# A change to a kernel

A Trainium2 kernel in Tile for eight cores. Each change is traced through the code before it is run; then its result is given, and at the end why.

## The inputs

From the reference program:

~~~python
D_MODEL = 1024
BATCH = 1
SEQ = 512
DEPTH = 2
CHUNK = 64
N_MEM = 256
D_MIX = D_MODEL
D_A = D_MIX // 2
D_B = D_MIX - D_A
HGRN_KDIM = 128
HGRN_HEADS = D_A // HGRN_KDIM
HGRN_VDIM = D_A // HGRN_HEADS
POOL_WINDOWS = (2, 4, 8, 16)
POOL_GROUPS = len(POOL_WINDOWS)
POOL_CH = D_B // POOL_GROUPS
D_IN = 4 * D_A + D_B
D_FF = ((8 * D_MODEL // 3) + 127) // 128 * 128
XA_HEADS = 4
XA_HEAD_DIM = D_MODEL // XA_HEADS
EPS = 1e-6
kernel_name = 'hymba_hgrn2_pool_macaron_memxattn'
_drawn_inputs = setup_float32
def setup_float32(seed: int = 0) -> dict:
    key = jax.random.key(0)
    ks = jax.random.split(key, 24)
    f32 = jnp.float32
    def nrm(k, shape, scale):
        return jax.random.normal(k, shape, f32) * scale
    def gain(k, shape):
        return 1.0 + 0.1 * jax.random.normal(k, shape, f32)
    L, D, F = DEPTH, D_MODEL, D_FF
    return {
        'x': nrm(ks[0], (BATCH, SEQ, D), 1.0),
        'mem': nrm(ks[1], (BATCH, N_MEM, D), 1.0),
        'ffn1_norm': gain(ks[2], (L, D)),
        'ffn1_w1': nrm(ks[3], (L, D, F), D ** -0.5),
        'ffn1_w3': nrm(ks[4], (L, D, F), D ** -0.5),
        'ffn1_w2': nrm(ks[5], (L, F, D), F ** -0.5),
        'mix_norm': gain(ks[6], (L, D)),
        'w_in': nrm(ks[7], (L, D, D_IN), D ** -0.5),
        'lb_logits': nrm(ks[8], (L, D_A), 1.0),
        'hgrn_norm': gain(ks[9], (L, D_A)),
        'pool_w': nrm(ks[10], (L, POOL_GROUPS, POOL_CH, POOL_CH), POOL_CH ** -0.5),
        'pool_scale': gain(ks[11], (L, D_B)),
        'w_out': nrm(ks[12], (L, D_MIX, D), D_MIX ** -0.5),
        'xa_norm': gain(ks[13], (L, D)),
        'mem_norm': gain(ks[14], (L, D)),
        'xa_wq': nrm(ks[15], (L, D, D), D ** -0.5),
        'xa_wkv': nrm(ks[16], (L, D, 2 * D), D ** -0.5),
        'xa_wo': nrm(ks[17], (L, D, D), D ** -0.5),
        'ffn2_norm': gain(ks[18], (L, D)),
        'ffn2_w1': nrm(ks[19], (L, D, F), D ** -0.5),
        'ffn2_w3': nrm(ks[20], (L, D, F), D ** -0.5),
        'ffn2_w2': nrm(ks[21], (L, F, D), F ** -0.5),
        'final_norm': gain(ks[22], (D,)),
    }
def setup_float32(seed=0):
    import zlib
    import numpy as np
    out = dict(_drawn_inputs(seed))
    spreads = {}
    factors = {'xa_norm': 4.622, 'mem_norm': 3.164}
    for name, (base, spread) in spreads.items():
        noise = np.random.default_rng([zlib.crc32(name.encode()), seed]).standard_normal(out[name].shape)
        drawn = base * np.exp(spread * noise) if base else spread * noise
        out[name] = __import__('jax').numpy.asarray(drawn.astype(out[name].dtype))
    for name, factor in factors.items():
        out[name] = (out[name] * factor).astype(out[name].dtype)
    return out
def setup_inputs():
    return {k: jnp.asarray(v).astype(jnp.bfloat16) for k, v in setup_float32(0).items()}
~~~

## The kernel

This version passes the check below.

~~~python
from contextlib import ExitStack
import numpy as np
import ml_dtypes
import concourse.bass as bass
from concourse import mybir
BF = mybir.dt.bfloat16
FH = mybir.dt.float16
I32 = mybir.dt.int32
F32 = mybir.dt.float32
ACTF = mybir.ActivationFunctionType
ALU = mybir.AluOpType
AX = mybir.AxisListType
GR = [list(range(8))]
CORES = ("core_a", "core_b", "hbm")
L = 2
EPS = 1e-6
TH = 256
TL = 32
FT = [(0, 128), (128, 128), (256, 96)]
def input_shard_spec():
    return {
        "ffn1_w1": (None, None, CORES),
        "ffn1_w3": (None, None, CORES),
        "ffn1_w2": (None, CORES, None),
        "ffn2_w1": (None, None, CORES),
        "ffn2_w3": (None, None, CORES),
        "ffn2_w2": (None, CORES, None),
    }
def _consts():
    s = np.arange(128)[:, None] % 32
    t = np.arange(32)[None, :]
    masks = np.zeros((128, 6, 32), np.float32)
    masks[:, 0] = s == t
    for j in range(5):
        masks[:, j + 1] = ((s >> (j + 1)) == (t >> (j + 1))) & (((s >> j) & 1) == 0) & (((t >> j) & 1) == 1)
    s = np.arange(128)[:, None]
    t = np.arange(128)[None, :]
    pool = np.zeros((4, 128, 3, 128), np.float32)
    for g, w in enumerate((2, 4, 8, 16)):
        d = t - s
        inside = (d >= 0) & (d < w)
        pool[g, :, 0] = inside / np.minimum(t + 1, w) - (s == t)
        pool[g, :, 1] = inside / w - (s == t)
        d = t + 128 - s
        pool[g, :, 2] = ((d >= 0) & (d < w)) / w
    cst = np.zeros((128, 5, 128), np.float32)
    cst[:, 0] = np.eye(128)
    cst[:, 1] = 1.0 / 1024
    cst[:, 2] = 1.0 / 128
    b = ml_dtypes.bfloat16
    rest = EPS
    for i in range(3):
        cst[i, 3] = np.float32(b(rest))
        rest -= float(b(rest))
        cst[i, 4] = 1.0
    return masks.astype(b), pool.astype(b), cst.astype(b)
class Emitter:
    def __init__(self):
        self.t = 0.0
        self.threads = []
        self.dma_t = 0.0
        self.pieces = []
        self.gate = None
        self.cur = None
        self.done = {}
    def add(self, gen, prio, at=0.0):
        self.threads.append([at, 1, prio, gen])
    def feed(self, lead):
        first = True
        while self.pieces and self.dma_t < self.t + lead and self.free(self.pieces[0]):
            self.one(first)
            first = False
    def free(self, p):
        return all(self.done.get(k, 0) >= n for k, n in p[3])
    def finish(self, key):
        self.done[key] = self.done.get(key, 0) + 1
    def one(self, gated):
        assert self.free(self.pieces[0]), self.pieces[0][2:]
        fn, dur, _, _ = self.pieces.pop(0)
        fn(self.gate if gated else None)
        self.dma_t = max(self.dma_t, self.t) + dur
    def need(self, label):
        last = max([i for i, p in enumerate(self.pieces) if p[2] == label], default=-1)
        for _ in range(last + 1):
            self.one(False)
    def run(self, lead):
        while self.threads:
            nxt = min(self.threads, key=lambda x: (x[0], x[1], x[2]))
            light = [x for x in self.threads if x[1] == 2 and x[0] <= self.t + 0.05]
            ready = [x for x in self.threads if x[1] != 2 and x[0] <= self.t + 0.05]
            if light:
                th = min(light, key=lambda x: (x[0], x[2]))
            elif ready:
                th = min(ready, key=lambda x: (x[1], x is not self.cur, x[2], x[0]))
            else:
                th = nxt
            if th[1] != 2:
                if th[0] > self.t + 0.8:
                    self.idle(th[0] - self.t - 0.5)
                self.t = max(self.t, th[0])
            self.feed(lead)
            alone = th[1] == 2
            if not alone:
                self.cur = th
            try:
                pe, lat, cls = next(th[3])
            except StopIteration:
                self.threads.remove(th)
                continue
            if alone:
                th[0] += lat
                if pe:
                    self.t = max(self.t, th[0] - lat) + pe
                    th[0] = self.t + lat
            else:
                self.t += pe
                th[0] = self.t + lat
            th[1] = cls
def kernel(tc, ins, outs):
    nc = tc.nc
    out = outs[0]
    ET = mybir.EngineType
    masks_np, pool_np, cst_np = _consts()
    masks_d = nc.inline_tensor(masks_np, name="hgrn_masks")
    pool_d = nc.inline_tensor(pool_np, name="pool_bands")
    cst_d = nc.inline_tensor(cst_np, name="cst_mats")
    with ExitStack() as es:
        P1 = es.enter_context(tc.sbuf_pool(name="p1", bufs=1))
        WF = es.enter_context(tc.sbuf_pool(name="wf", bufs=2))
        WM = es.enter_context(tc.sbuf_pool(name="wm", bufs=1))
        WO = es.enter_context(tc.sbuf_pool(name="wo", bufs=2))
        WK = es.enter_context(tc.sbuf_pool(name="wk", bufs=1))
        HGs = [es.enter_context(tc.sbuf_pool(name="hg%d" % h, bufs=1)) for h in range(2)]
        SCs = [es.enter_context(tc.sbuf_pool(name="sc%d" % h, bufs=3)) for h in range(2)]
        LVs = [es.enter_context(tc.sbuf_pool(name="lv%d" % h, bufs=3)) for h in range(2)]
        SP_ = es.enter_context(tc.sbuf_pool(name="sp", bufs=3))
        PS = es.enter_context(tc.psum_pool(name="ps", bufs=7))
        PW = es.enter_context(tc.psum_pool(name="pw", bufs=1))
        def big(h):
            return PS.tile([128, 512], F32, name="big", tag="ps")
        def sm(h, shape=(128, 256), dt=F32):
            return PS.tile(list(shape), dt, name="sm", tag="ps")
        E = Emitter()
        def mm(*a, **k):
            E.gate = nc.tensor.matmul(*a, **k)
            return E.gate
        warm = PW.tile([128, 512], F32, name="warm")
        wsrc = P1.tile([128, 256], BF, name="wsrc")
        nc.vector.memset(wsrc[:], 1.0)
        def keep_warm(idle):
            for _ in range(int(idle / 0.16)):
                nc.tensor.matmul(warm[:, 0:256], lhsT=wsrc[:, 0:128], rhs=wsrc[:], start=True, stop=True)
        E.idle = keep_warm
        pid = nc.sync.partition_id()
        head = pid // 2
        par = pid % 2
        hbuf = [[P1.tile([128, 8, 4, TL], FH, name="hb%d%d" % (h, i)) for i in range(2)] for h in range(2)]
        rbuf = [[P1.tile([128, 8, 128], FH, name="rb%d%d" % (h, i)) for i in range(2)] for h in range(2)]
        mbuf = [P1.tile([128, 8, 128], FH, name="mb%d" % h) for h in range(2)]
        SM = [P1.tile([128, 8, 256], FH, name="scm%d" % i) for i in range(4)]
        OM = [P1.tile([128, 8, 256], FH, name="oum%d" % i) for i in range(4)]
        X = [P1.tile([128, 8, TL], F32, name="x%d" % h) for h in range(2)]
        memn = P1.tile([128, 2, 1024], FH, name="memn")
        memT = P1.tile([128, 8, 256], FH, name="memT")
        fins = [memn[:].rearrange("p m (r d) -> p (m r) d", r=4), memT[:]]
        shared = fins + [t[:] for t in hbuf[0] + hbuf[1] + rbuf[0] + rbuf[1] + mbuf + SM + OM]
        cc = es.enter_context(tc.collective(replica_groups=GR, shared_outs=shared, sems=56))
        sems = list(cc.sems)
        es.enter_context(tc.manual_schedule(engines={ET.PE, ET.DVE, ET.Activation, ET.Pool, ET.SP}))
        def gather_many(dsts, srcs, gap):
            rv = sems.pop(0)
            n = 0
            for d, sr in zip(dsts, srcs):
                n += cc.remote_dma_broadcast_einops(d, sr, remote_sem=rv, repeat="R p f -> S p R f")
                E.dma_t = max(E.dma_t, E.t) + 1.456
                yield 0.0, gap, 0
            cc.wait_inc(rv, n, acquire=list(dsts))
        def exchange(dst, src, mode, dur=1.456):
            rv = sems.pop(0)
            if mode == "ag":
                i = cc.remote_dma_broadcast_einops(dst, src, remote_sem=rv, repeat="R p f -> S p R f")
            else:
                i = cc.remote_dma_broadcast_einops(dst, src, remote_sem=rv, rearrange="R p S f -> S p R f")
            cc.wait_inc(rv, i, acquire=[dst])
            E.dma_t = max(E.dma_t, E.t) + dur
        cst = P1.tile([128, 5, 128], BF, name="cst")
        gin = P1.tile([128, 128], BF, name="gin")
        gin2 = P1.tile([128, 128], BF, name="gin2")
        G = P1.tile([128, 128], F32, name="G")
        G2 = P1.tile([128, 128], F32, name="G2")
        F67 = [P1.tile([128, 2, 128], FH, name="f67%d" % h) for h in range(2)]
        for h in range(2):
            nc.gpsimd.memset(F67[h][:], 0.0)
        masks = P1.tile([128, 6, 32], BF, name="masks")
        bands = P1.tile([128, 3, 128], BF, name="bands")
        pw = P1.tile([128, L, 128], BF, name="pw")
        xin = WF.tile([64, 1024], BF, name="xin", tag="w2")
        mem_t = WF.tile([128, 2, 1024], BF, name="mem_t", tag="w1")
        msq = WF.tile([128, 1024], FH, name="msq", tag="w3")
        nc.vector.memset(gin[:], 0.0)
        nc.vector.memset(gin2[:], 0.0)
        for h in range(2):
            nc.sync.dma_start(out=xin[h * 32:(h + 1) * 32, :], in_=ins["x"][0, bass.ds(pid * 32 + h * 256, 32), :])
        nc.scalar.dma_start(out=cst[:], in_=cst_d[:, :, :])
        gcol = {}
        nc.scalar.dma_start(out=gin[0:16, :], in_=ins["ffn1_norm"][:, :].rearrange("l (k p) -> (l k) p", p=128))
        for l in range(L):
            gcol["ffn1_norm", l] = (G, l * 8)
        nc.sync.dma_start(out=mem_t[:], in_=ins["mem"][0].rearrange("(m p) d -> p m d", p=128))
        identb = cst[:, 0, :]
        ones_d = cst[:, 1, :]
        eps_l, eps_r = cst[0:3, 3, :], cst[0:3, 4, 0:TL]
        idh = P1.tile([128, 128], FH, name="idh")
        nc.vector.tensor_copy(idh[:], identb)
        ident = idh[:]
        def small_loads():
            r = 0
            for nm in ("mix_norm", "xa_norm", "mem_norm", "ffn2_norm"):
                nc.scalar.dma_start(out=gin2[r:r + 16, :], in_=ins[nm][:, :].rearrange("l (k p) -> (l k) p", p=128))
                for l in range(L):
                    gcol[nm, l] = (G2, r + l * 8)
                r += 16
            nc.scalar.dma_start(out=gin2[r:r + 8, :], in_=ins["final_norm"][:].rearrange("(k p) -> k p", p=128))
            gcol["final_norm", 0] = (G2, r)
            r += 8
            for nm in ("lb_logits", "hgrn_norm", "pool_scale"):
                nc.sync.dma_start(out=gin2[r:r + 2, :], in_=ins[nm][:, bass.ds(head * 128, 128)])
                for l in range(L):
                    gcol[nm, l] = (G2, r + l)
                r += 2
        def small_loads2():
            nc.sync.dma_start(out=masks[:], in_=masks_d[:, :, :])
            nc.sync.dma_start(out=bands[:], in_=pool_d[bass.ds(head, 1), :, :, :].rearrange("a p b c -> (a p) b c"))
            for l in range(L):
                nc.sync.dma_start(out=pw[:, l, :], in_=ins["pool_w"][l, bass.ds(head, 1), :, :].rearrange("a p b -> (a p) b"))
        def gain(nm, l):
            t, c = gcol[nm, l]
            return t[:, c:c + 8]
        def gscal(nm, l, k=0, n=1):
            t, c = gcol[nm, l]
            return t[:, c + k:c + k + n]
        W = {}
        def piece(label, dur, emit, after=()):
            def fn(gate):
                d = emit()
                if gate is not None:
                    tc.add_manual_dep(d.ins, gate.ins.name, mybir.DependencyInfo(mybir.DependencyClass.Sync, mybir.DependencyReason.DATA), reason="weight pacing")
            E.pieces.append((fn, dur, label, after))
        def get(label, make):
            if label not in W:
                W[label] = make()
            return W[label]
        def plan_ffn(pre, l):
            key = (pre, l)
            after = [((pre, 0), 2)] if l else []
            def make():
                return {"w1": WF.tile([128, 8, 352], BF, name="w1"), "w3": WF.tile([128, 8, 352], BF, name="w3"),
                        "w2": WF.tile([128, 3, 1024], BF, name="w2")}
            for n in ("w1", "w3"):
                for j in range(3):
                    k0, k1 = ((0, 3), (3, 6), (6, 8))[j]
                    def emit(n=n, k0=k0, k1=k1):
                        t = get(key, make)[n]
                        return nc.sync.dma_start(out=t[:, k0:k1, :], in_=ins[pre + "_" + n][l][k0 * 128:k1 * 128, :].rearrange("(k p) n -> p k n", p=128))
                    piece(key, 0.273 * (k1 - k0), emit, after)
            for j in range(3):
                def emit(j=j):
                    t = get(key, make)["w2"]
                    fm = FT[j][1]
                    return nc.sync.dma_start(out=t[0:fm, j, :], in_=ins[pre + "_w2"][l][j * 128:j * 128 + fm, :])
                piece((key, "w2"), 0.75, emit, after)
        def plan_wout(l):
            key = ("w_out", l)
            def emit(j):
                t = get(key, lambda: WO.tile([128, 2, 512], BF, name="w_out"))
                src = ins["w_out"][l].rearrange("(j r) n -> j r n", j=2)
                return nc.sync.dma_start(out=t[:, j, :], in_=src[j, bass.ds(head * 128, 128), bass.ds(par * 512, 512)])
            for j in range(2):
                piece(key, 0.4, lambda j=j: emit(j))
        def plan_kv(l):
            key = ("kv", l)
            after = [("mem", 1)] if l else []
            def emit(j, kh):
                t = get(key, lambda: WM.tile([128, 8, 2, 256], BF, name="wkv"))
                src = ins["xa_wkv"][l].rearrange("(k p) (j n) -> p k j n", p=128, j=2)
                return nc.sync.dma_start(out=t[:, kh * 4:kh * 4 + 4, j, :], in_=src[:, kh * 4:kh * 4 + 4, j, bass.ds(head * 256, 256)])
            def emit_q():
                t = get(("wqs", l), lambda: WM.tile([128, 4, 256], BF, name="wqs"))
                return nc.sync.dma_start(out=t[:], in_=ins["xa_wq"][l, bass.ds(par * 512, 512), bass.ds(head * 256, 256)].rearrange("(k p) n -> p k n", p=128))
            def emit_o():
                t = get(("wos", l), lambda: WM.tile([128, 2, 512], BF, name="wos"))
                return nc.sync.dma_start(out=t[:], in_=ins["xa_wo"][l, bass.ds(head * 256, 256), bass.ds(par * 512, 512)].rearrange("(k p) n -> p k n", p=128))
            for j in range(2):
                for kh in range(2):
                    piece(key, 0.76, lambda j=j, kh=kh: emit(j, kh), after)
            piece(("wqs", l), 0.8, emit_q, after)
            piece(("wos", l), 0.8, emit_o, after)
        def plan_win(l):
            for j in (1, 0, 2, 4, 3):
                for kh in range(2):
                    def emit(j=j, kh=kh):
                        t = get(("in", l), lambda: WK.tile([128, 8, 5, 128], BF, name="win"))
                        src = ins["w_in"][l].rearrange("(k p) (j n) -> p k j n", p=128, j=5)
                        return nc.sync.dma_start(out=t[:, kh * 4:kh * 4 + 4, j, :], in_=src[:, kh * 4:kh * 4 + 4, j, bass.ds(head * 128, 128)])
                    piece(("in", l), 0.73, emit, [(("in", 0), 2)] if l else [])
        def rsqrt(h, m, n, pe=0.0):
            y = HGs[h].tile([128, n], F32, name="rsy%d" % n)
            t = HGs[h].tile([128, n], F32, name="rst%d" % n)
            nc.vector.tensor_scalar(y[:].bitcast(I32), m.bitcast(I32), -0.5, float(0x5F3759DF), ALU.mult, ALU.add)
            yield pe, 0.23, 2
            nc.vector.tensor_tensor(t[:], y[:], y[:], ALU.mult)
            yield 0.0, 0.23, 2
            nc.vector.tensor_tensor(t[:], t[:], m, ALU.mult)
            yield 0.0, 0.23, 2
            nc.vector.scalar_tensor_tensor(t[:], t[:], -10.0 / 3, t[:], ALU.add, ALU.mult)
            yield 0.0, 0.23, 2
            nc.vector.scalar_tensor_tensor(y[:], t[:], 5.0, y[:], ALU.add, ALU.mult)
            yield 0.0, 0.23, 2
            return y
        def norm(h, g, res, parts=1):
            HG = HGs[h]
            sq = HG.tile([128, 8, TL], BF, name="sq")
            nc.scalar.activation(sq[:], X[h][:], ACTF.Square)
            xg = SCs[h].tile([128, 8, TL], F32, name="xg", tag="s")
            nc.vector.tensor_tensor(xg[:], X[h][:], g.unsqueeze(2).to_broadcast([128, 8, TL]), ALU.mult)
            yield 0.0, 0.5, 0
            ps = sm(h, (128, TL))
            mm(ps[:], lhsT=eps_l, rhs=eps_r, start=True, stop=False)
            for k in range(8):
                mm(ps[:], lhsT=ones_d, rhs=sq[:, k, :], start=False, stop=(k == 7))
            y = yield from rsqrt(h, ps[:], TL, 0.23)
            hn = HG.tile([128, 8, TL], FH, name="hn", tag="hn")
            for i in range(parts):
                k0, k1 = i * 8 // parts, (i + 1) * 8 // parts
                nc.vector.scalar_tensor_tensor(hn[:, k0:k1, :], xg[:, k0:k1, :], 0.375, y[:].unsqueeze(1).to_broadcast([128, k1 - k0, TL]), ALU.mult, ALU.mult)
            res.append(hn)
            if first_norm:
                first_norm.pop()
                if not first_norm:
                    keep_warm(4.0)
        first_norm = [0, 0]
        def gather(h, g):
            res = []
            yield from norm(h, g, res, 2)
            hn = res[0]
            for i in range(2):
                exchange(hbuf[h][i][:].rearrange("p r k t -> p r (k t)"), hn[:, i * 4:i * 4 + 4, :].rearrange("p k t -> p (k t)"), "ag", 0.73)
        def ffn(h, l, pre):
            HG, SC = HGs[h], SCs[h]
            yield from gather(h, gain(pre + "_norm", l))
            yield 0.0, 2.9, 1
            key = (pre, l)
            E.need(key)
            w = W[key]
            ha = hbuf[h]
            hid = HG.tile([128, 3, TH], FH, name="hid")
            def up(ps, wn, fi):
                f0, fm = FT[fi]
                for k in range(8):
                    mm(ps[0:fm, :], lhsT=w[wn][:, k, f0:f0 + fm], rhs=ha[k // 4][:, :, k % 4, :], start=(k == 0), stop=(k == 7))
            def tanh(ps, n, fm):
                th = SC.tile([128, n], F32, name="th", tag="s")
                nc.scalar.activation(th[0:fm, :], ps[0:fm, 0:n], ACTF.Tanh, scale=0.5)
                return th
            def gate(th, pa, pb, n, fm, dst):
                u = SC.tile([128, n], F32, name="u", tag="s")
                nc.vector.scalar_tensor_tensor(u[0:fm, :], th[0:fm, :], 1.0, pa[0:fm, 0:n], ALU.add, ALU.mult)
                nc.vector.tensor_tensor(dst, u[0:fm, :], pb[0:fm, 0:n], ALU.mult)
            pa, pb = big(h), big(h)
            for fi in range(2):
                up(pa[:, fi * 256:fi * 256 + 256], "w1", fi)
                yield 1.05, 0.0, 1
            th = tanh(pa, 512, 128)
            for fi in range(2):
                up(pb[:, fi * 256:fi * 256 + 256], "w3", fi)
                yield 1.05, 0.0, 1
            gate(th, pa, pb, 512, 128, hid[:, 0:2, :].rearrange("p f t -> p (f t)"))
            pa, pb = sm(h), sm(h)
            up(pa[:], "w1", 2)
            th = tanh(pa, 256, 96)
            yield 1.05, 0.0, 1
            up(pb[:], "w3", 2)
            gate(th, pa, pb, 256, 96, hid[0:96, 2, :])
            yield 1.05, 0.0, 1
            E.need((key, "w2"))
            snd = [HG.tile([128, 8, 4, TL], FH, name="snd%d" % i, tag="snd%d" % i) for i in range(2)]
            rb = rbuf[h]
            for mq in range(2):
                pss = [big(h) for _ in range(2)]
                for fi0, fi1 in ((0, 2), (2, 3)):
                    for pi in range(2):
                        for mi in range(2):
                            m = mq * 4 + pi * 2 + mi
                            for fi in range(fi0, fi1):
                                fm = FT[fi][1]
                                mm(pss[pi][:, mi * 256:(mi + 1) * 256], lhsT=w["w2"][0:fm, fi, m * 128:(m + 1) * 128], rhs=hid[0:fm, fi, :],
                                   start=(fi == 0 and mi == 0), stop=(fi == 2), skip_group_check=True)
                    if fi0 == 0:
                        yield 1.05, 0.0, 1
                for pi in range(2):
                    src = pss[pi][:].rearrange("p (m s t) -> p m s t", m=2, s=8)
                    dst = snd[mq][:, :, pi * 2:pi * 2 + 2, :].rearrange("p s m t -> p m s t")
                    if pi == 0:
                        nc.scalar.activation(dst, src, ACTF.Copy, scale=0.25)
                    else:
                        nc.vector.tensor_scalar(dst, src, 0.25, None, ALU.mult)
                exchange(rb[mq][:], snd[mq][:].rearrange("p s m t -> p s (m t)"), "a2a", 0.73)
                if mq == 0:
                    yield 0.53, 0.0, 1
            E.finish(key)
            yield 0.53, 2.6, 0
            for i in range(2):
                ps = sm(h, (128, 128))
                for s in range(8):
                    last = mm(ps[:], lhsT=ident, rhs=rb[i][:, s, :], start=(s == 0), stop=(s == 7))
                xv = X[h][:, i * 4:i * 4 + 4, :].rearrange("p k t -> p (k t)")
                nc.vector.tensor_tensor(xv, xv, ps[:], ALU.add)
            if pre == "ffn2" and l == 0:
                summed.append(last)
            yield 1.05, 0.45, 2
        summed = []
        st = {}
        def mixer(h, l):
            HG, SC, LV = HGs[h], SCs[h], LVs[h]
            yield from gather(h, gain("mix_norm", l))
            yield 0.0, 2.9, 1
            E.need(("in", l))
            win = W["in", l]
            ha = hbuf[h]
            def proj(ps, j):
                for k in range(8):
                    mm(ps, lhsT=win[:, k, j, :], rhs=ha[k // 4][:, :, k % 4, :], start=(k == 0), stop=(k == 7))
            fp, qp = sm(h), sm(h)
            proj(fp[:], 1)
            tz = SC.tile([128, TH], F32, name="tz", tag="s")
            nc.scalar.activation(tz[:], fp[:], ACTF.Tanh, scale=0.5)
            yield 1.05, 0.0, 1
            proj(qp[:], 0)
            f = HG.tile([128, TH], F32, name="f")
            nc.vector.tensor_scalar(f[:], tz[:], homlb[:, l:l + 1], flb[:, l:l + 1], ALU.mult, ALU.add)
            qk = LV.tile([128, 2, TH], FH, name="qk0", tag="qk")
            nc.vector.tensor_scalar(qk[:, 1, :], tz[:], -0.5, 0.5, ALU.mult, ALU.add)
            q0 = HG.tile([128, TH], FH, name="q0")
            nc.scalar.activation(q0[:], qp[:], ACTF.Copy, scale=omlb[:, l:l + 1])
            nc.vector.tensor_tensor(qk[:, 0, :], q0[:], f[:], ALU.mult)
            yield 1.05, 0.0, 1
            iu = big(h)
            proj(iu[:, 0:256], 2)
            yield 1.05, 0.0, 1
            proj(iu[:, 256:512], 4)
            iuT = HG.tile([128, 2, TH], FH, name="iuT")
            nc.scalar.activation(iuT[:].rearrange("p j t -> p (j t)"), iu[:], ACTF.Copy)
            tots = {0: f}
            qks = {0: qk}
            def total(lv):
                nb = TH >> lv
                tv = tots[lv - 1][:].rearrange("p (b two) -> p b two", two=2)
                tn = HG.tile([128, nb], F32, name="tot%d" % lv)
                nc.vector.tensor_tensor(tn[:], tv[:, :, 0], tv[:, :, 1], ALU.mult)
                tots[lv] = tn
            def level_update(lv):
                s = 1 << (lv - 1)
                nb = TH // (2 * s)
                old, new = qks[lv - 1], LV.tile([128, 2, TH], FH, name="qk%d" % lv, tag="qk")
                moved = [[512, 128], [256 - s, 2], [2 * s, nb], [1, s]]
                kept = [[512, 128], [256 + s, 2], [2 * s, nb], [1, s]]
                tot = tots[lv - 1]
                nc.vector.tensor_tensor(bass.AP(new[:].tensor, s, moved), bass.AP(old[:].tensor, s, moved),
                                        bass.AP(tot[:].tensor, 0, [[2 * nb, 128], [1, 2], [2, nb], [0, s]]), ALU.mult)
                nc.scalar.activation(bass.AP(new[:].tensor, 0, kept), bass.AP(old[:].tensor, 0, kept), ACTF.Copy)
                total(lv)
                qks[lv] = new
            level_update(1)
            yield 1.05, 0.0, 1
            gp = sm(h)
            proj(gp[:], 3)
            E.finish(("in", l))
            tg = SC.tile([128, TH], F32, name="tg", tag="s")
            nc.scalar.activation(tg[:], gp[:], ACTF.Tanh, scale=0.5)
            ivp = sm(h, (128, 2, 2, 128), FH)
            for c in range(2):
                for j in range(2):
                    nc.tensor.transpose(ivp[:, c, j, :], iuT[:, j, c * 128:(c + 1) * 128], ident)
            iuv = HG.tile([128, 2, 2, 128], FH, name="iuv")
            nc.vector.tensor_copy(iuv[:], ivp[:])
            sg = HG.tile([128, TH], F32, name="sg")
            nc.vector.scalar_tensor_tensor(sg[:], tg[:], 1.0, gp[:], ALU.add, ALU.mult)
            nc.gpsimd.tensor_scalar(sg[:], sg[:], ngh[:, l:l + 1], None, ALU.mult)
            yield 1.3, 0.5, 0
            am = HG.tile([128, 6, 2, 32], FH, name="am")
            G = sm(h, (128, 6, 2, 32))
            far = sm(h, (128, 320))
            def low(lv):
                kk = qks[max(lv - 1, 0)][:, 1, :]
                qq = q0[:] if lv == 0 else qks[lv - 1][:, 0, :]
                for c in range(2):
                    for b in range(4):
                        t0 = c * 128 + b * 32
                        mm(G[b * 32:b * 32 + 32, lv, c, :], lhsT=kk[:, t0:t0 + 32], rhs=qq[:, t0:t0 + 32], start=True, stop=True, tile_position=(0, b * 32))
            oT = HG.tile([128, TH], FH, name="oT")
            yT = HG.tile([128, TH], FH, name="yT")
            while h == 1 and ("u", l) not in st:
                yield 0.0, 0.3, 0
            pp = sm(h)
            for c in range(2):
                first = h == 0 and c == 0
                mm(pp[:, c * 128:(c + 1) * 128], lhsT=iuv[:, c, 1, :], rhs=bands[:, 0 if first else 1, :], start=True, stop=first)
                if not first:
                    prev = iuv[:, 0, 1, :] if c == 1 else st["u", l]
                    mm(pp[:, c * 128:(c + 1) * 128], lhsT=prev, rhs=bands[:, 2, :], start=False, stop=True)
            if h == 0:
                st["u", l] = iuv[:, 1, 1, :]
            pT = HG.tile([128, TH], FH, name="pT")
            nc.scalar.activation(pT[:], pp[:], ACTF.Copy)
            low(0)
            level_update(2)
            low(1)
            level_update(3)
            yield 0.55, 0.7, 0
            py = sm(h)
            mm(py[:], lhsT=pw[:, l, :], rhs=pT[:], start=True, stop=True)
            nc.scalar.activation(yT[:], py[:], ACTF.Copy, scale=gscal("pool_scale", l))
            low(2)
            level_update(4)
            low(3)
            level_update(5)
            yield 0.5, 0.85, 0
            low(4)
            level_update(6)
            low(5)
            nc.vector.tensor_tensor(am[:], G[:], masks[:].unsqueeze(2).to_broadcast([128, 6, 2, 32]), ALU.mult)
            k5, q5 = qks[5][:, 1, :], qks[5][:, 0, :]
            for c in range(2):
                for b in (0, 2):
                    t0 = c * 128 + b * 32
                    mm(far[b * 32:b * 32 + 32, 256 + c * 32:288 + c * 32], lhsT=k5[:, t0:t0 + 32], rhs=q5[:, t0 + 32:t0 + 64],
                       start=True, stop=True, tile_position=(0, b * 32))
            level_update(7)
            yield 0.4, 0.95, 0
            k6, q6 = qks[6][:, 1, :], qks[6][:, 0, :]
            for c in range(2):
                mm(far[0:64, 128 + c * 64:192 + c * 64], lhsT=k6[:, c * 128:c * 128 + 64], rhs=q6[:, c * 128 + 64:c * 128 + 128],
                   start=True, stop=True, tile_position=(0, 0))
            level_update(8)
            k7, q7 = qks[7][:, 1, :], qks[7][:, 0, :]
            q8, k8 = qks[8][:, 0, :], qks[8][:, 1, :]
            yield 0.1, 0.65, 0
            mm(far[:, 0:128], lhsT=k7[:, 0:128], rhs=q7[:, 128:256], start=True, stop=True)
            f8 = HG.tile([128, 128], FH, name="f8")
            fz = F67[h]
            nc.scalar.activation(f8[:], far[:, 0:128], ACTF.Copy)
            nc.vector.tensor_copy(fz[0:64, :, 64:128], far[0:64, 128:256].rearrange("p (c t) -> p c t", c=2))
            for b in (0, 2):
                nc.vector.tensor_copy(fz[b * 32:b * 32 + 32, :, b * 32 + 32:b * 32 + 64], far[b * 32:b * 32 + 32, 256:320].rearrange("p (c t) -> p c t", c=2))
            yield 0.1, 0.65, 0
            while h == 1 and ("S", l) not in st:
                yield 0.0, 0.3, 0
            op = sm(h)
            for c in range(2):
                cs = slice(c * 128, c * 128 + 128)
                if h == 1:
                    mm(op[:, cs], lhsT=q8[:, cs], rhs=st["S", l][:], start=(c == 0), stop=False, skip_group_check=True)
                for lv in range(6):
                    for b in range(4):
                        p = slice(b * 32, b * 32 + 32)
                        mm(op[p, cs], lhsT=am[p, lv, c, :], rhs=iuv[p, c, 0, :], start=(lv == 0 and c == 0 and h == 0),
                           stop=False, tile_position=(b * 32, b * 32), skip_group_check=True)
                mm(op[:, cs], lhsT=fz[:, c, :], rhs=iuv[:, c, 0, :], start=False, stop=(c == 0), skip_group_check=True)
                if c == 1:
                    mm(op[:, cs], lhsT=f8[:], rhs=iuv[:, 0, 0, :], start=False, stop=True, skip_group_check=True)
            osq = HG.tile([128, TH], FH, name="osq")
            oss = HG.tile([128, 4], F32, name="oss")
            for c in range(2):
                nc.scalar.activation(osq[:, c * 128:(c + 1) * 128], op[:, c * 128:(c + 1) * 128], ACTF.Square, accum_out=oss[:, c:c + 1])
            yield 1.1, 0.65, 2
            nc.vector.tensor_scalar(oss[:, 2:4], oss[:, 0:2], 1.0 / 128, EPS, ALU.mult, ALU.add)
            yield 0.0, 0.23, 2
            orr = yield from rsqrt(h, oss[:, 2:4], 2)
            on = HG.tile([128, TH], FH, name="on")
            for c in range(2):
                nc.vector.tensor_scalar(on[:, c * 128:(c + 1) * 128], op[:, c * 128:(c + 1) * 128], orr[:, c:c + 1], 0.375, ALU.mult, ALU.mult)
            yield 0.0, 0.5, 0
            otp = sm(h, (128, TH), FH)
            for c in range(2):
                nc.tensor.transpose(otp[:, c * 128:(c + 1) * 128], on[:, c * 128:(c + 1) * 128], ident)
            nc.vector.tensor_tensor(oT[:], otp[:], sg[:], ALU.mult)
            yield 0.13, 0.6, 0
            E.need(("w_out", l))
            wo = W["w_out", l]
            snd = HG.tile([128, 8, 4, TL], FH, name="sndm", tag="snd0")
            for pi in range(2):
                ps = big(h)
                for mi in range(2):
                    m = pi * 2 + mi
                    for j, src in ((1, yT), (0, oT)):
                        mm(ps[:, mi * 256:(mi + 1) * 256], lhsT=wo[:, j, m * 128:(m + 1) * 128], rhs=src[:], start=(j == 1), stop=(j == 0))
                src = ps[:].rearrange("p (m s t) -> p m s t", m=2, s=8)
                dst = snd[:, :, pi * 2:pi * 2 + 2, :].rearrange("p s m t -> p m s t")
                if pi == 0:
                    nc.scalar.activation(dst, src, ACTF.Copy)
                else:
                    nc.vector.tensor_copy(dst, src)
            E.finish(("w_out", l))
            mb = mbuf[h]
            exchange(mb[:], snd[:].rearrange("p s m t -> p s (m t)"), "a2a", 0.73)
            if h == 0:
                yield 1.05, 0.0, 1
                kt_ps = sm(h, (128, 2, 128), FH)
                for c in range(2):
                    nc.tensor.transpose(kt_ps[:, c, :], k8[:, c * 128:(c + 1) * 128], ident)
                kt = HG.tile([128, 2, 128], FH, name="kt")
                nc.scalar.activation(kt[:], kt_ps[:], ACTF.Copy)
                yield 0.13, 0.6, 1
                sp = sm(h, (128, 128))
                for c in range(2):
                    mm(sp[:], lhsT=kt[:, c, :], rhs=iuv[:, c, 0, :], start=(c == 0), stop=(c == 1))
                S = SP_.tile([128, 128], FH, name="S")
                nc.scalar.activation(S[:], sp[:], ACTF.Copy)
                st["S", l] = S
                yield 0.13, 1.2, 0
            else:
                yield 1.05, 2.6, 0
            ps = sm(h)
            mv = mb[:].rearrange("p (g r) f -> p g (r f)", r=2)
            for g in range(4):
                mm(ps[:], lhsT=ident, rhs=mv[:, g, :], start=(g == 0), stop=(g == 3))
            xv = X[h][:].rearrange("p k t -> p (k t)")
            nc.vector.tensor_tensor(xv, xv, ps[:], ALU.add)
            yield 0.53, 0.45, 2
        def xattn(h, l):
            HG, SC = HGs[h], SCs[h]
            while len(sent) <= l:
                yield 0.0, 1.0, 0
            res = []
            yield from norm(h, gain("xa_norm", l), res)
            hn = res[0]
            yield 0.0, 0.5, 0
            sp = sm(h)
            for k in range(8):
                for hh in range(4):
                    mm(sp[hh * 32:(hh + 1) * 32, :], lhsT=hn[:, k, :], rhs=SM[k % 4][:, 2 * hh + k // 4, :],
                       start=(k == 0), stop=(k == 7), tile_position=(0, hh * 32), skip_group_check=True)
            nmx = HG.tile([128, 1], F32, name="nmx")
            nc.vector.tensor_reduce(nmx[:], sp[:], axis=AX.X, op=ALU.max, negate=True)
            yield 1.1, 0.55, 2
            p = SC.tile([128, 256], F32, name="pe", tag="s")
            sums = HG.tile([128, 1], F32, name="sums")
            nc.scalar.activation(p[:], sp[:], ACTF.Exp, bias=nmx[:], accum_out=sums[:])
            yield 0.0, 0.5, 2
            rsm = HG.tile([128, 1], F32, name="rsm")
            nc.vector.reciprocal(rsm[:], sums[:])
            yield 0.0, 0.2, 2
            pb = HG.tile([128, 256], FH, name="pbf")
            nc.vector.tensor_scalar(pb[:], p[:], rsm[:], None, ALU.mult)
            yield 0.0, 0.45, 0
            tp = sm(h, (128, 2, 128), FH)
            for mt in range(2):
                nc.tensor.transpose(tp[:, mt, :], pb[:, mt * 128:(mt + 1) * 128], ident)
            pt = HG.tile([128, 2, 128], FH, name="ptT")
            nc.vector.tensor_copy(pt[:], tp[:])
            yield 0.13, 0.5, 0
            op = sm(h, (128, 8, TL))
            for m in range(8):
                for i in range(8):
                    hh, mt = i // 2, i % 2
                    c = (m % 4) * 128
                    mm(op[:, m, :], lhsT=OM[mt * 2 + c // 256][:, 2 * hh + m // 4, c % 256:c % 256 + 128],
                       rhs=pt[:, mt, hh * 32:(hh + 1) * 32], start=(i == 0), stop=(i == 7))
                if m == 3:
                    yield 0.8, 0.0, 0
            nc.vector.tensor_tensor(X[h][:], X[h][:], op[:], ALU.add)
            yield 0.8, 0.45, 2
        mss = P1.tile([128, 4], F32, name="mss")
        def memory():
            yield 0.0, 0.0, 2
            for m in range(2):
                nc.scalar.activation(msq[:, 0:1024], mem_t[:, m, :], ACTF.Square, scale=1.0 / 16, accum_out=mss[:, m:m + 1])
            nc.vector.tensor_scalar(mss[:, 2:4], mss[:, 0:2], 0.25, EPS, ALU.mult, ALU.add)
            mr = yield from rsqrt(1, mss[:, 2:4], 2)
            for m in range(2):
                nc.vector.tensor_scalar(memn[:, m, :], mem_t[:, m, :], mr[:, m:m + 1], 0.375, ALU.mult, ALU.mult)
            yield 0.0, 1.5, 1
            yield from memory_layer(0)
            yield 0.0, 2.0, 1
            yield from memory_layer(1)
        sent = []
        def memory_layer(l):
            E.need(("kv", l))
            wkv = W["kv", l]
            for k in range(8):
                tp = sm(1, (128, 256), FH)
                for m in range(2):
                    nc.tensor.transpose(tp[:, m * 128:(m + 1) * 128], memn[:, m, k * 128:(k + 1) * 128], ident)
                g = gscal("mem_norm", l, k)
                if k % 2:
                    nc.scalar.activation(memT[:, k, :], tp[:], ACTF.Copy, scale=g)
                else:
                    nc.vector.tensor_scalar(memT[:, k, :], tp[:], g, None, ALU.mult)
                if k % 4 == 3:
                    yield 0.6, 0.3, 1
            kvT = []
            for j in range(2):
                ps = big(1)
                for d in range(2):
                    for k in range(8):
                        mm(ps[:, d * 256:(d + 1) * 256], lhsT=wkv[:, k, j, d * 128:(d + 1) * 128], rhs=memT[:, k, :], start=(k == 0), stop=(k == 7))
                t = P1.tile([128, 2, 256], FH, name="kvT%d" % j)
                nc.scalar.activation(t[:].rearrange("p d m -> p (d m)"), ps[:], ACTF.Copy, scale=(1.0 / 16, 1.0)[j])
                kvT.append(t)
                yield 2.1, 0.0, 1
            if l == 0:
                E.finish("mem")
            E.need(("wqs", l))
            wqs = W["wqs", l]
            wqT = P1.tile([128, 2, 4, 128], BF, name="wqT")
            tp = sm(1, (128, 2, 4, 128), BF)
            for d in range(2):
                for k in range(4):
                    nc.tensor.transpose(tp[:, d, k, :], wqs[:, k, d * 128:(d + 1) * 128], identb)
            nc.vector.tensor_copy(wqT[:], tp[:])
            yield 0.53, 1.2, 1
            E.need(("wos", l))
            wos = W["wos", l]
            snds = P1.tile([128, 2, 4, 256], FH, name="snds")
            for i in range(2):
                ps = big(1)
                for ki in range(2):
                    for d in range(2):
                        mm(ps[:, ki * 256:(ki + 1) * 256], lhsT=wqT[:, d, i * 2 + ki, :], rhs=kvT[0][:, d, :], start=(d == 0), stop=(d == 1))
                nc.scalar.activation(snds[:, 0, i * 2:i * 2 + 2, :].rearrange("p k m -> p (k m)"), ps[:], ACTF.Copy)
            yield 1.05, 0.0, 1
            for i in range(2):
                ps = big(1)
                for d in range(2):
                    mm(ps[:], lhsT=kvT[1][:, d, i * 128:(i + 1) * 128], rhs=wos[:, d, :], start=(d == 0), stop=(d == 1))
                nc.vector.tensor_copy(snds[:, 1, i * 2:i * 2 + 2, :].rearrange("p k m -> p (k m)"), ps[:])
            yield 1.05, 0.5, 1
            if l == 1:
                while len(summed) < 2:
                    yield 0.0, 1.0, 1
                for i in range(2):
                    c = nc.gpsimd.tensor_copy(snds[:, i, :, 0:1], snds[:, i, :, 0:1])
                    for x in summed:
                        tc.add_manual_dep(c.ins, x.ins.name, mybir.DependencyInfo(mybir.DependencyClass.Sync, mybir.DependencyReason.DATA), reason="layer-0 readers done")
            yield from gather_many([t[:] for t in SM], [snds[:, 0, i, :] for i in range(4)], (1.5, 2.0)[l])
            yield from gather_many([t[:] for t in OM], [snds[:, 1, i, :] for i in range(4)], (1.5, 2.0)[l])
            sent.append(l)
            yield 0.0, 0.0, 1
        def final(h):
            HG = HGs[h]
            res = []
            yield from norm(h, gain("final_norm", 0), res)
            hn = res[0]
            yield 0.0, 0.5, 0
            tp = sm(h, (128, 256), FH)
            for k in range(8):
                j = k // 2
                nc.tensor.transpose(tp[32 * j:32 * j + 32, (k % 2) * 128:(k % 2) * 128 + 128], hn[:, k, :], ident, tile_position=(0, 32 * j))
            fo = HG.tile([128, 256], BF, name="fo", tag="snd0")
            nc.vector.tensor_copy(fo[:], tp[:])
            fin = fins[h]
            exchange(fin, fo[:].bitcast(FH), "ag")
            hb = fin.bitcast(BF)
            for j in range(4):
                nc.sync.dma_start(out=out[0, h * 256:(h + 1) * 256, j * 256:(j + 1) * 256].rearrange("(r t) d -> t r d", t=TL), in_=hb[32 * j:32 * j + 32, :, :])
            yield 0.5, 0.0, 0
        plan_ffn("ffn1", 0)
        plan_kv(0)
        for l in range(L):
            if l == 1:
                plan_ffn("ffn1", 1)
            plan_win(l)
            plan_wout(l)
            plan_ffn("ffn2", l)
            if l == 0:
                plan_kv(1)
        small_loads()
        E.need(("ffn1", 0))
        xps = sm(0, (128, 8, 64), BF)
        for k in range(8):
            nc.tensor.transpose(xps[:, k, :], xin[:, k * 128:(k + 1) * 128], identb[0:64, 0:64])
        for h in range(2):
            nc.vector.tensor_copy(X[h][:], xps[:, :, h * 32:(h + 1) * 32])
        gps = sm(0, (128, 128), BF)
        nc.tensor.transpose(gps[:], gin[:], identb)
        nc.vector.tensor_copy(G[:], gps[:])
        lb = P1.tile([128, 2], F32, name="lb")
        omlb = P1.tile([128, 2], F32, name="omlb")
        homlb = P1.tile([128, 2], F32, name="homlb")
        flb = P1.tile([128, 2], F32, name="flb")
        ngh = P1.tile([128, 2], F32, name="ngh")
        lt = P1.tile([128, 8], F32, name="lt")
        small_loads2()
        def setup2():
            yield 0.0, 8.0, 1
            gps = sm(1, (128, 128), BF)
            nc.tensor.transpose(gps[:], gin2[:], identb)
            nc.vector.tensor_copy(G2[:], gps[:])
            l0, l1 = gscal("lb_logits", 0), gscal("lb_logits", 1)
            nc.vector.tensor_tensor(lt[:, 0:1], l0, l1, ALU.max)
            nc.vector.tensor_scalar(lt[:, 1:3], gscal("lb_logits", 0, 0, 2), lt[:, 0:1], None, ALU.subtract)
            nc.scalar.activation(lt[:, 3:5], lt[:, 1:3], ACTF.Exp)
            nc.vector.tensor_tensor(lt[:, 5:6], lt[:, 3:4], lt[:, 4:5], ALU.add)
            nc.vector.reciprocal(lt[:, 6:7], lt[:, 5:6])
            nc.vector.memset(lb[:, 0:1], 0.0)
            nc.vector.tensor_tensor(lb[:, 1:2], lt[:, 4:5], lt[:, 6:7], ALU.mult)
            nc.vector.tensor_scalar(omlb[:], lb[:], -1.0, 1.0, ALU.mult, ALU.add)
            nc.vector.tensor_scalar(homlb[:], omlb[:], 0.5, None, ALU.mult)
            nc.vector.tensor_tensor(flb[:], lb[:], homlb[:], ALU.add)
            nc.vector.tensor_scalar(ngh[:], gscal("hgrn_norm", 0, 0, 2), 0.5, None, ALU.mult)
            yield 0.1, 0.5, 1
            yield from memory()
        def half(h):
            for l in range(L):
                yield from ffn(h, l, "ffn1")
                yield from mixer(h, l)
                yield from xattn(h, l)
                yield from ffn(h, l, "ffn2")
            yield from final(h)
        E.t = 0.0
        E.add(half(0), 0)
        E.add(half(1), 1)
        E.add(setup2(), 0.5)
        E.run(1.0)
~~~

## The check

Each version is built for the chip and then run in the instruction-level simulator with its race detector on. The run must end, and the outputs must be finite and agree with the reference within bounds. A version can fail by a data race, a semaphore race, a deadlock, NaN or inf, wrong values, a read of memory that it has not written, or a refusal by the build. The simulator fills memory that was never written with NaN and refuses most reads of bytes that still belong to an earlier tile. Tile gives a tile its slot at its first write; tiles of one tag take their slots in the order in which the code first writes them, while other ready work may be reordered; a deadlock over slots is found when the kernel is built. The race detector takes semaphore waits and drains, with what follows from them, as order. Queue order serves between TensorE's matmuls and transposes, except in the row-tile case below; on another engine it does not order a compute instruction's write after an earlier compute instruction's read, whatever the distance. It also counts as data races, when nothing orders them, two engines on one PSUM bank and 32-partition quadrant, reads included; two matmuls from different row tiles of one tiling mode into one bank and quadrant; and two Pool instructions in which different Q7 cores both read or both write the same 16 partitions, the cores being counted from each operand's start partition. A wait on an engine's compute instruction covers its earlier compute instructions. Most reads of SBUF or PSUM bytes last written under another tensor's name are refused, padding included.

## Change 1, to the kernel above

~~~diff
--- before.py
+++ after.py
@@ -194,11 +194,15 @@
         masks = P1.tile([128, 6, 32], BF, name="masks")
         bands = P1.tile([128, 3, 128], BF, name="bands")
         pw = P1.tile([128, L, 128], BF, name="pw")
-        xin = WF.tile([64, 1024], BF, name="xin", tag="w2")
+        early = WF.tile([128, 3072], BF, name="early", tag="w2")
+        xrow = early[:, 0:2048].rearrange("p (m d) -> p m d", m=2)
+        xin = early[0:64, 2048:3072]
         mem_t = WF.tile([128, 2, 1024], BF, name="mem_t", tag="w1")
         msq = WF.tile([128, 1024], FH, name="msq", tag="w3")
         nc.vector.memset(gin[:], 0.0)
         nc.vector.memset(gin2[:], 0.0)
+        for m in range(2):
+            nc.sync.dma_start(out=xrow[:, m, :], in_=ins["x"][0, m * 128:(m + 1) * 128, :])
         for h in range(2):
             nc.sync.dma_start(out=xin[h * 32:(h + 1) * 32, :], in_=ins["x"][0, bass.ds(pid * 32 + h * 256, 32), :])
         nc.scalar.dma_start(out=cst[:], in_=cst_d[:, :, :])
@@ -206,7 +210,6 @@
         nc.scalar.dma_start(out=gin[0:16, :], in_=ins["ffn1_norm"][:, :].rearrange("l (k p) -> (l k) p", p=128))
         for l in range(L):
             gcol["ffn1_norm", l] = (G, l * 8)
-        nc.sync.dma_start(out=mem_t[:], in_=ins["mem"][0].rearrange("(m p) d -> p m d", p=128))
         identb = cst[:, 0, :]
         ones_d = cst[:, 1, :]
         eps_l, eps_r = cst[0:3, 3, :], cst[0:3, 4, 0:TL]
@@ -334,11 +337,6 @@
                 k0, k1 = i * 8 // parts, (i + 1) * 8 // parts
                 nc.vector.scalar_tensor_tensor(hn[:, k0:k1, :], xg[:, k0:k1, :], 0.375, y[:].unsqueeze(1).to_broadcast([128, k1 - k0, TL]), ALU.mult, ALU.mult)
             res.append(hn)
-            if first_norm:
-                first_norm.pop()
-                if not first_norm:
-                    keep_warm(4.0)
-        first_norm = [0, 0]
         def gather(h, g):
             res = []
             yield from norm(h, g, res, 2)
@@ -347,8 +345,9 @@
                 exchange(hbuf[h][i][:].rearrange("p r k t -> p r (k t)"), hn[:, i * 4:i * 4 + 4, :].rearrange("p k t -> p (k t)"), "ag", 0.73)
         def ffn(h, l, pre):
             HG, SC = HGs[h], SCs[h]
-            yield from gather(h, gain(pre + "_norm", l))
-            yield 0.0, 2.9, 1
+            if (h, l, pre) != (0, 0, "ffn1"):
+                yield from gather(h, gain(pre + "_norm", l))
+                yield 0.0, 2.9, 1
             key = (pre, l)
             E.need(key)
             w = W[key]
@@ -774,16 +773,45 @@
             plan_ffn("ffn2", l)
             if l == 0:
                 plan_kv(1)
+        E.need(("ffn1", 0))
+        nc.sync.dma_start(out=mem_t[:], in_=ins["mem"][0].rearrange("(m p) d -> p m d", p=128))
         small_loads()
-        E.need(("ffn1", 0))
+        keep_warm(3.5)
+        gps = sm(0, (128, 128), BF)
+        nc.tensor.transpose(gps[:], gin[:], identb)
+        nc.vector.tensor_copy(G[:], gps[:])
+        xss = P1.tile([128, 4], F32, name="xss")
+        xsn = memT[:].rearrange("p (m k) t -> p m (k t)", m=2)
+        for m in range(2):
+            nc.scalar.activation(msq[:], xrow[:, m, :], ACTF.Square, accum_out=xss[:, m:m + 1])
+        nc.vector.tensor_scalar(xss[:, 2:4], xss[:, 0:2], 1.0 / 1024, EPS, ALU.mult, ALU.add)
+        chain = rsqrt(0, xss[:, 2:4], 2)
+        while True:
+            try:
+                next(chain)
+            except StopIteration as e:
+                xr = e.value
+                break
+        for m in range(2):
+            nc.vector.tensor_scalar(xsn[:, m, :], xrow[:, m, :], xr[:, m:m + 1], 0.375, ALU.mult, ALU.mult)
+        for i in range(2):
+            tp = sm(0, (128, 4, 256), FH)
+            for k in range(4):
+                for m in range(2):
+                    nc.tensor.transpose(tp[:, k, m * 128:(m + 1) * 128], xsn[:, m, (i * 4 + k) * 128:(i * 4 + k + 1) * 128], ident)
+            for k in range(4):
+                dst = hbuf[0][i][:, :, k, :]
+                src = tp[:, k, :].rearrange("p (r t) -> p r t", r=8)
+                g = gscal("ffn1_norm", 0, i * 4 + k)
+                if k % 2:
+                    nc.scalar.activation(dst, src, ACTF.Copy, scale=g)
+                else:
+                    nc.vector.tensor_scalar(dst, src, g, None, ALU.mult)
         xps = sm(0, (128, 8, 64), BF)
         for k in range(8):
             nc.tensor.transpose(xps[:, k, :], xin[:, k * 128:(k + 1) * 128], identb[0:64, 0:64])
         for h in range(2):
             nc.vector.tensor_copy(X[h][:], xps[:, :, h * 32:(h + 1) * 32])
-        gps = sm(0, (128, 128), BF)
-        nc.tensor.transpose(gps[:], gin[:], identb)
-        nc.vector.tensor_copy(G[:], gps[:])
         lb = P1.tile([128, 2], F32, name="lb")
         omlb = P1.tile([128, 2], F32, name="omlb")
         homlb = P1.tile([128, 2], F32, name="homlb")
~~~

### Trace

1. Hunks in order.
 - `early` [128,3072] BF replaces `xin` in tag "w2"; `xrow` and `xin` are views of it. Two new SP loads of x rows 0..255 fill `xrow`.
 - The `mem_t` load (tag "w1") is removed from its early place.
 - `first_norm` and its `keep_warm(4.0)` are removed from `norm`.
 - `ffn` skips the gather for (0, 0, "ffn1"), so two exchanges and two semaphores go.
 - Setup: `E.need(("ffn1", 0))` comes first, then the `mem_t` load, `keep_warm(3.5)`, and G earlier. A local norm of 256 tokens uses `msq` (tag "w3"), `xss`, `memT` as scratch, `rsy2`/`rst2` of HGs[0] and two PSUM tiles. It writes `hbuf[0][0..1]`.

2. Views and space. `early` is 6144 bytes per partition, equal to `w2` (3*1024*2), so the tag does not grow. `xrow` takes columns 0..2047 on 128 partitions and `xin` columns 2048..3071 on 64. Two DMAs write `xrow[:, m, :]` and two write the 64 rows of `xin`, all under the name `early`. The unwritten rows 64..127 of the last third are read by nothing. New space is `xss`, 16 bytes. Closed.

3. Slot order. Does the moved `mem_t` load make a slot cycle? Tag "w1" was first written as mem_t, ffn1/0, ffn2/0, ffn1/1, ffn2/1. It is now ffn1/0, mem_t, ffn2/0, and so on. If slots go round in order, ffn2/0's w1 waits for all reads of ffn1/0's w1, half 1's included.
 If its DMA were emitted before half 1's `up` calls, the SP queue could stall. The pieces ahead of it sum to 4.37+2.25+4.64+7.3+0.8 = 19.36, and exchanges add 0.73 each: half 1's gather, half 0's a2a and half 0's mixer gather add 4.38. Thus `feed(1.0)` reaches it near t = 22.7.
 Half 0's ffn takes 6.3 for `up` plus 3.16, ending near 9.5. Half 1 is then ready, and its `yield 1.05, 0.0, 1` keeps it current except for short class-0 steps, so its `up` calls are emitted by about 17. Half 0's `E.need(("w_out", 0))` stops before ffn2. The reads precede the waiting DMA in code, and no cycle forms.

4. Tag "w3": w3 of ffn1/0 is written in `E.need`, then `msq` at the new Square, then w3 of ffn2/0. `msq` is written again in `memory()` at about t = 8 to 12, the same tile and still before ffn2/0. Its last access precedes the third claim. Tag "w2": `early` first, then w2 of ffn1/0; the label `(key, "w2")` is not reached by `E.need(("ffn1", 0))`. `early` is last read by the `xps` transposes, before `E.run`. Closed.

5. Other assertions. `one` asserts `self.free`. Does the earlier start of half 0 break one? ffn1/1 needs ("ffn1",0) twice and win/1 needs ("in",0) twice. Half 0 reaches both only after xattn 0, which waits on `sent`, hence on the whole of memory layer 0, and after ffn2/0; half 1's layer-0 ffn1 and projections have many microseconds of its idle time by then. ffn2/1 needs both halves' ffn2/0; layer-1 xattn waits for `sent` of layer 1, which waits for `len(summed) == 2`. Closed.

6. Values of the local norm. Square has scale 1, so `xss[:,m]` is the sum of 1024 squares; the next line multiplies by 1/1024 and adds EPS. fp16 holds the squares in `msq`, and the sum comes from the accumulator output.
 `rsqrt` yields y(t²-10t/3+5), and the 0.375 completes the Newton-like step. The manual loop runs the generator to `StopIteration` and takes `e.value`, the tile y. `xr[:, m:m+1]` is read before any later rsy2 allocation. Finite and right.

7. Layout. `xsn` views `memT` (8*256) as [128,2,1024]. Trip i=0,k=0,m=0 transposes channels 0..127 of tokens 0..127 into `tp[:,0,0:128]`; i=0,k=2,m=1 uses channels 256..383 of tokens 128..255; the last, i=1,k=3,m=1, uses 896..1023.
 `src` splits 256 tokens into r=8, t=32: token r*32+t. Core r's half-0 tokens are `pid * 32 + 0*256`, the same numbering as `hbuf[0][i][:, r, k, t]`. The gain column is `i*4+k` of G, matching channel block i*4+k. All 8 blocks of 256 tokens are written, so `up` reads nothing unwritten.

8. PSUM. `tp` is 4*256*2 = 2048 bytes, one bank; fp16 in and out, unit step, even count, which the Trainium skill lets land element by element. The even k are read by DVE and the odd k by ACT in the same bank and quadrants. Is that a bank conflict? No `tile_critical` surrounds these reads, and Tile's bank tracker orders any same-bank pair of two engines within a tensor. Both copies therefore get waits. Four setup tiles fit in seven slots, each read right after it is filled.

9. Engine order at setup. PE: warm matmuls on `wsrc` (memset earlier), gps, xsn transposes, xps. DVE: G copy, then the chain, then `xsn`, then the even copies. ACT: small loads, Squares, odd copies. Each wait points to an earlier line, so there is no cycle. G is filled before `gscal` is used. `ident` was filled near the start from `cst`.

10. Scratch in `memT`. DVE writes it, PE reads it, and memory layer 0 rewrites it by ACT and DVE. These are tile accesses under one name and get waits. Remote cores write `memT` only in `final(1)`, after exchanges which depend on all this.

11. `hbuf[0]` is also a remote target. Can a peer's mixer gather land before the local copies or the `up` reads, now that no first gather exists? The peer's mixer `hn` needs its X, which needs both a2a receipts from all eight cores. This core sends each a2a from `snd`, which needs `hid`, and `hid` needs every `up` over both `hbuf[0]` buffers. So the peer's write follows this core's reads and writes. `wait_inc` with `acquire` then hands the new bytes to the mixer.

12. Lost synchronisation. The removed gather paired its own semaphore and increments, so no wait remains for them; use falls from 50 of 56 to 48. The first remote writes now go to `hbuf[1]`, `rbuf[0]` or SM, none touched locally before, and the earlier first exchange likewise had no exchange ahead of it.
 `E.gate` may be None at the first feed, which `piece` handles. `first_norm` has no other user. Closed.

13. Weighing. No fault was found. The riskiest access is the local write of `hbuf[0][i]`, a buffer peers later write; it is closed by `exchange(rb[mq][:], ...)`, whose data depend on the `up` reads. The next risk is the reordered "w1" tag, closed by the feed pacing. The forecast is a pass.

Verdict before the run: it passes the check (chance of passing: 83 in 100).

### Result

The version read memory that it had not written, or went out of bounds.

~~~text
concourse.bass_interp.WorkerFailure: Worker process crashed during simulation: 2 (exit code 1), 3 (exit code 1), 4 (exit code 1), 5 (exit code 1), 6 (exit code 1), 7 (exit code 1), 8 (exit code 1)
Worker 2 raised RuntimeError: Attempt to read data for sbuf tensor G2_172 (id: 33) accessed memory that's uninitialized
(The other workers' errors are in this exception's `raised`, and on stderr.)
~~~

## Trying a fix

`G2` is read before anything wrote it. Only `setup2` fills it, after its own `yield 0.0, 8.0, 1`, whose 8.0 counts from the thread's first turn. Formerly half 0's norm yielded class 0 at t=0, so the other threads started. With the gather skipped, half 0 yields `1.05, 0.0, 1` and stays `E.cur`. Six `up` calls and 3.16 more hold everything until 9.46, so `setup2` resumes at 17.46. Half 0 returns at 12.06 and reaches the mixer norm's multiply by `gain("mix_norm", 0)` near 13.6, before the fill stands in code. A repair must give `setup2` its first turn before half 0 becomes a continuous class-1 thread. A short class-0 yield in the skipped branch does so and also starts half 1's gather, held back by the same slip.

~~~diff
--- before.py
+++ after.py
@@ -346,5 +346,7 @@
         def ffn(h, l, pre):
             HG, SC = HGs[h], SCs[h]
-            if (h, l, pre) != (0, 0, "ffn1"):
+            if (h, l, pre) == (0, 0, "ffn1"):
+                yield 0.0, 0.5, 0
+            else:
                 yield from gather(h, gain(pre + "_norm", l))
                 yield 0.0, 2.9, 1
~~~

`setup2` takes its first turn at t=0 and is ready at 8.0. Half 0 pauses near 10.2; `setup2` then beats half 1 on priority and fills `G2`, some 4 before the mixer norm. Half 1's gather now precedes half 0's projections, as before the change. The ffn2 load still comes near 22.8, after half 1's `up` calls near 17, so the "w1" order should hold. A hidden fault in later layers remains the main risk. Chance of passing: 83 in 100.

The patched version passed the check.

The pass confirms that `setup2`'s early turn puts the `G2` fill ahead of its reader, a real cure that keeps the local norm; nothing ran on a chip. The first half keeps its skipped gather and gives up only its place at time 0. "`setup2` resumes at 17.46" is only its earliest time: half 1 is current then. "near 17" comes out near 17.9, and "near 22.8" near 24.2, with half 1's a2a counted. Half 1's gather does not precede all of half 0's `up` calls, as it did before the change: its two exchanges are emitted after the third of the six. "A repair must" is too strict as well: a fill of `G2` before `E.run` would also stand ahead of the reader.

## Why change 1 failed

The rule is from code and message: Tile takes its own dependencies in written order, so in straight code a read written first gets no wait for a later write. `E.run` takes, among ready threads of equal class 0 or 1, the current thread first. Before the change the gather's `yield 0.0, 0.5, 0` let the other threads take their first turns at once. A chip would take whatever bytes lie there as gains, so harm.

The trace in hindsight. Step 9 is true of what it lists but stopped short. It says "G is filled before `gscal` is used" and names only `G`, so step 13's "No fault was found" was wrong. No step asked who writes `G2` before `gain("mix_norm", l)`, though `setup2` begins with `yield 0.0, 8.0, 1`. Step 3 even computed the end of half 0's ffn near 9.5 and used the rule of the current thread, without asking when `setup2` first ran.

Step 3 also has half 1's `up` calls emitted by about 17. In the failing version half 1 still owed its gather, so they start near 14.3 and end near 20.6. Its "near t = 22.7" leaves out half 1's two a2a exchanges, 1.46 more, which put the ffn2 load near 24.2; the reads still precede it. In the patched version that gather runs early, and they end near 17.9.

Step 4 puts the second use of `msq` "at about t = 8 to 12". In the failing version it cannot come before 17.46 plus the 0.5 after the `G2` copy, so its claimed margin before ffn2's `w3` was not shown.

The semaphore count in step 12, 50 then 48, is right.

To carry over. When a yield or wait is removed from one generator of an emission scheduler like this one, replay the picks from t = 0 and check that every tile another generator writes is still written, in emission order, before its first read.
